# A change to a kernel

A Trainium2 kernel in raw Bass. Each change is traced through the code before it is run; then its result is given, and at the end why.

## The inputs

From the reference program:

~~~python
D_MODEL = 1024
BATCH = 1
SEQ = 512
DEPTH = 1
DEC_BATCH = 8
DEC_SEQ = 8
PAST_LEN = 4096
PAGE_SIZE = 128
N_META = 16
NORM_EPS = 1e-6
CONV_A_DIM = D_MODEL
CONV_A_W = 3
SSD_INNER = 2 * D_MODEL
SSD_HEADDIM = 64
SSD_HEADS = SSD_INNER // SSD_HEADDIM
SSD_STATE = 128
SSD_GROUPS = 4
SSD_HPG = SSD_HEADS // SSD_GROUPS
SSD_CONV_W = 4
SSD_CONV_DIM = SSD_INNER + 2 * SSD_GROUPS * SSD_STATE
SSD_CHUNK = 128
IN_DIM = 3 * CONV_A_DIM + SSD_INNER + SSD_CONV_DIM + SSD_HEADS + 2 * D_MODEL
PEER_HEADS = 8
N_KEYS = 128
N_EXPERTS = N_KEYS * N_KEYS
PEER_TOPK = 16
PEER_QDIM = 256
PEER_HALF = PEER_QDIM // 2
PEER_BLOCK = 256
kernel_name = 'hybrid_shortconv_ssd_peer_step'
_drawn_inputs = setup_inputs
def setup_inputs(seed: int = 0) -> dict:
    key = jax.random.key(seed)
    ks = jax.random.split(key, 32)
    f32 = jnp.float32
    nrm = lambda k, shape, scale: jax.random.normal(k, shape, f32) * scale
    dt_init = jnp.exp(jax.random.uniform(ks[10], (DEPTH, SSD_HEADS), f32, math.log(1e-3), math.log(1e-1)))
    return {
        'x_prompt': nrm(ks[0], (BATCH, SEQ, D_MODEL), 1.0),
        'x_sample': nrm(ks[1], (DEC_BATCH, DEC_SEQ, D_MODEL), 1.0),
        'state_conv_a': nrm(ks[2], (DEPTH, DEC_BATCH, CONV_A_W - 1, CONV_A_DIM), 1.0),
        'state_conv_ssd': nrm(ks[3], (DEPTH, DEC_BATCH, SSD_CONV_W - 1, SSD_CONV_DIM), 1.0),
        'state_ssm': nrm(ks[4], (DEPTH, DEC_BATCH, SSD_HEADS, SSD_HEADDIM, SSD_STATE), 0.1),
        'meta_tokens': nrm(ks[5], (N_META, D_MODEL), 1.0),
        'norm_mix_w': 1.0 + nrm(ks[6], (DEPTH, D_MODEL), 0.02),
        'w_in': nrm(ks[7], (DEPTH, D_MODEL, IN_DIM), D_MODEL ** -0.5),
        'conv_a_w': nrm(ks[8], (DEPTH, CONV_A_W, CONV_A_DIM), CONV_A_W ** -0.5),
        'w_a_out': nrm(ks[9], (DEPTH, CONV_A_DIM, D_MODEL), CONV_A_DIM ** -0.5),
        'ssd_conv_w': nrm(ks[11], (DEPTH, SSD_CONV_W, SSD_CONV_DIM), SSD_CONV_W ** -0.5),
        'ssd_conv_b': nrm(ks[12], (DEPTH, SSD_CONV_DIM), 0.01),
        'ssd_dt_bias': dt_init + jnp.log(-jnp.expm1(-dt_init)),
        'ssd_a_log': jnp.log(jax.random.uniform(ks[13], (DEPTH, SSD_HEADS), f32, 1.0, 16.0)),
        'ssd_d': 1.0 + nrm(ks[14], (DEPTH, SSD_HEADS), 0.1),
        'ssd_norm_w': 1.0 + nrm(ks[15], (DEPTH, SSD_INNER), 0.02),
        'w_ssd_out': nrm(ks[16], (DEPTH, SSD_INNER, D_MODEL), SSD_INNER ** -0.5),
        'w_o': nrm(ks[17], (DEPTH, D_MODEL, D_MODEL), D_MODEL ** -0.5),
        'norm_ffn_w': 1.0 + nrm(ks[18], (DEPTH, D_MODEL), 0.02),
        'peer_w_q': nrm(ks[19], (DEPTH, D_MODEL, PEER_HEADS * PEER_QDIM), D_MODEL ** -0.5),
        'peer_sub_keys': nrm(ks[20], (DEPTH, PEER_HEADS, 2, N_KEYS, PEER_HALF), PEER_HALF ** -0.5),
        'peer_u': nrm(ks[21], (DEPTH, N_EXPERTS, D_MODEL), D_MODEL ** -0.5),
        'peer_v': nrm(ks[22], (DEPTH, N_EXPERTS, D_MODEL), PEER_HEADS ** -0.5),
        'norm_final_w': 1.0 + nrm(ks[23], (D_MODEL,), 0.02),
    }
def setup_inputs(seed=0):
    import zlib
    import numpy as np
    out = dict(_drawn_inputs(seed))
    spreads = {}
    factors = {'ssd_conv_b': 3.666, 'ssd_norm_w': 8.775, 'norm_final_w': 24.361, 'norm_ffn_w': 12.853}
    for name, (base, spread) in spreads.items():
        noise = np.random.default_rng([zlib.crc32(name.encode()), seed]).standard_normal(out[name].shape)
        drawn = base * np.exp(spread * noise) if base else spread * noise
        out[name] = __import__('jax').numpy.asarray(drawn.astype(out[name].dtype))
    for name, factor in factors.items():
        out[name] = (out[name] * factor).astype(out[name].dtype)
    return out
~~~

## The kernel

This version passes the check below. Parts that the changes do not touch are left out, as marked.

~~~python
from contextlib import ExitStack
import concourse.bass as bass
from concourse import mybir
ALU = mybir.AluOpType
ACT = mybir.ActivationFunctionType
AX = mybir.AxisListType
F32 = mybir.dt.float32
F32R = mybir.dt.float32r
U32 = mybir.dt.uint32
P = 128
D = 1024
KT = D // P
N_META, SEQ = 16, 512
DEC_B, DEC_L = 8, 8
TP = N_META + SEQ
TS = DEC_B * DEC_L
T = TP + TS
HF = T // 2
HP = TP - HF
EPS = 1e-6
HEADS, HEADDIM, STATE = 32, 64, 128
GROUPS, HPG = 4, 8
GW = HPG * HEADDIM
XT = 2 * D // P
CT = XT + 2 * GROUPS
HA, HS = 2, 3
LA = HA + TP + DEC_B * (HA + DEC_L)
LS = HS + TP + DEC_B * (HS + DEC_L)
CHUNKS = [(0, N_META)] + [(N_META + P * c, P) for c in range(SEQ // P)] + [(TP, TS)]
NC = len(CHUNKS)
PH, NKEYS, TOPK = 8, 128, 16
TT = [(t, min(P, T - t)) for t in range(0, T, P)]
TB = 16
NB = T // TB
GI = 8
NG = NKEYS // GI
# ... lines 37 to 62 stand in the diff
    with ExitStack() as ctx:
        def at(name, off, shape, dt=F32):
            n = 4
            for s in shape[1:]:
                n *= s
            assert base + off + n <= end, (name, off + n, end - base)
            return nc.alloc_sbuf_tensor_at(name, shape, dt, offset=base + off)
        def sem(name):
            return ctx.enter_context(nc.semaphore(name))
        TW = 4 * T
        LSB, LAB = ((4 * w + 31) // 32 * 32 for w in (LS, LA))
# ... lines 74 to 81 left out
        ident = const("ident", [P, P])
# ... lines 83 to 87 left out
        ones = const("ones", [P, P])
# ... lines 89 to 93 left out
        news = const("news", [P, CT, 1 + DEC_B, HS])
        R_HT = pos[0]
        R_RING = R_HT + 2 * KT * TW
        R_XS = R_RING + (RAW + 4) * 4 * D
        R1 = R_XS + XT * TW
        R_TMP = R1 + 2 * KT * TW
        R_X = R_TMP + 18400
# ... lines 101 to 108 stand in the diff
        w_hi = at("w_hi", R_RING + RAW * 4 * D, [P, 2, D], F32R)
        w_lo = at("w_lo", R_RING + (RAW + 2) * 4 * D, [P, 2, D], F32R)
        x = at("x", R_X, [P, KT, T])
        xs = at("xs", R_XS, [P, XT, T])
        bc = at("bc", R1, [P, 2 * GROUPS, T])
        tmp = [at(f"tmp{i}", R_TMP + i * TW, [P, T]) for i in range(7)]
        sq, hf, var, inv, nw = tmp[0:2], tmp[2:4], tmp[4], tmp[5], tmp[6]
# ... lines 116 to 119 left out
        def scr(name, shape):
            n = 4
            for s in shape[1:]:
                n *= s
            r = at(name, spos[0], shape)
            spos[0] += (n + 31) // 32 * 32
            return r
        dq = scr("dq", [P, T])
        sp = [at(f"sp{i}", R_C + i * TW, [HEADS, T]) for i in range(4)]
        reset = scr("reset", [HEADS, T])
        dqT = scr("dqT", [P, NC, P])
        NE = NC - 1 + DEC_B
        bde = scr("bde", [HEADS, HEADS, NE])
        dend = scr("dend", [P, HEADS, NE])
        bd = scr("bd", [HEADS, HPG, P])
        wT = scr("wT", [P, HPG, P])
        xdt = scr("xdt", [P, GW])
        xde = scr("xde", [P, GW])
        ysb = scr("ysb", [P, GW])
        state = scr("state", [P, GROUPS, GW])
        bT = scr("bT", [P, P])
        cbm = scr("cbm", [P, P])
        bTm = scr("bTm", [TS, DEC_B, P])
# ... lines 143 to 160 stand in the diff
        def tk(name, shape, dt=F32):
            n = 4
            for s in shape[1:]:
# ... lines 164 to 166 left out
            assert tpos[0] <= R_X
# ... lines 168 to 192 left out
        ps = ctx.enter_context(nc.psum_tensor("ps", [P, 8, 512], F32))
        acc = [ps[:, 0:2, 0:HF], ps[:, 2:4, 0:HF]]
        ssp = ps[:, 4:6, 0:HF]
        S0, S1, S2, S3 = (ps[:, 4 + i, :] for i in range(4))
# ... lines 197 to 199 left out
        s_w = sem("weights_split")
        s_unit = sem("unit_used")
        s_accf = [sem("acc0_read"), sem("acc1_read")]
# ... lines 203 to 208 left out
        s_sq = sem("squares_ready")
        s_ss = sem("squares_summed")
        s_var = sem("variance_ready")
# ... lines 212 to 220 left out
        s_ds = sem("decays_ready")
        s_de = sem("decay_exp_done")
        s_dT = sem("decays_transposed")
        s_dTs = sem("decays_copied")
        s_bd = sem("head_rows_ready")
# ... lines 226 to 230 left out
        s_ysb = sem("chunk_output_ready")
        s_st = sem("chunk_states")
        s_state = sem("state_updated")
        s_yT = sem("output_turned")
        s_y2 = sem("output_merged")
        s_pl = sem("sample_state_loaded")
# ... lines 237 to 250 stand in the diff
        s_n = sem("group_normed_split")
        s_mf = sem("merge_ready")
        s_mhi = sem("merge_hi")
# ... lines 254 to 279 left out
        s_out = sem("states_stored")
        block = ctx.enter_context(nc.Block())
        def halves(a):
            return a.rearrange("p (a t) -> p a t", a=2)
        def pieces(a, line, h):
            tail = line[:, h + TP:].rearrange("p (b r) -> p b r", b=DEC_B)
            return [(a[:, 0, :], line[:, h:h + HF]), (a[:, 1, 0:HP], line[:, h + HF:h + TP]),
                    (a[:, 1, HP:HF].rearrange("p (b r) -> p b r", b=DEC_B), tail[:, :, h:])]
        def sample_view(a):
# ... lines 289 to 296 stand in the diff
        def _(sp_):
            sp_.dma_start(x[:], xT).then_inc(s_x, 16)
            sp_.dma_start(col[:], cols).then_inc(s_in, 16)
# ... lines 300 to 302 left out
            for n in range(RAW):
                sp_.dma_start(raw[:, n, :], units[n]).then_inc(ld[n], 16)
            def stream(n, r):
                sp_.wait_ge(s_w, n - RAW + 1)
                sp_.dma_start(raw[:, r, :], units[bass.ds(n, 1)].rearrange("a p k -> (a p) k")).then_inc(ld[r], 16)
# ... lines 308 to 310 left out
            for n in range(UNITS // RAW * RAW, UNITS):
                sp_.wait_ge(s_w, n - RAW + 1)
                sp_.dma_start(raw[:, n % RAW, :], units[n]).then_inc(ld[n % RAW], 16)
        @block.gpsimd
        def _(pool):
            chain = [0]
            def link(ins):
                chain[0] += 1
                ins.then_inc(s_pc, 1)
                pool.wait_ge(s_pc, chain[0])
# ... lines 321 to 340 left out
            def split_unit(r, s, landed, used, hi_done):
                pool.wait_ge(ld[r], landed)
                if used is not None:
                    pool.wait_ge(s_unit, used)
                pool.sem_inc(s_wbeg, 1)
                pool.tensor_scalar(w_hi[:, s, :], raw[:, r, :], 1.0, 1.0, ALU.mult, ALU.mult).then_inc(s_whi, 1)
                pool.wait_ge(s_whi, hi_done)
                pool.tensor_tensor(w_lo[:, s, :], raw[:, r, :], w_hi[:, s, :].bitcast(F32), ALU.subtract)\
                    .then_inc(s_w, 1)
# ... lines 350 to 353 left out
                    split_unit(r, r % 2, i * 16 + 16, i * RAW + r - 1, i * RAW + r + 1)
            for n in range(UNITS // RAW * RAW, UNITS):
                split_unit(n % RAW, n % 2, 16 * (n // RAW + 1), n - 1, n + 1)
# ... lines 357 to 372 stand in the diff
                for u in range(units_):
                    pe.wait_ge(s_w, n + u + 1)
                    unit(n + u, L, mov_hi, mov_lo, u * KT, u == 0, u == units_ - 1)
            def square_sums(r):
                for k in range(KT):
                    pe.wait_ge(s_sq, KT * r + k + 1)
                    for h in range(2):
                        last = mm(ssp[:, h, :], ones[:], sq[k % 2][:, h * HF:(h + 1) * HF],
                                  start=k == 0, stop=k == KT - 1)
                    last.then_inc(s_ss, 1)
# ... lines 383 to 398 stand in the diff
                for g in range(GROUPS):
                    s = c * GROUPS + g
                    ch = slice(t0, t0 + n)
                    Bg, Cg = bc[:, g, ch], bc[:, GROUPS + g, ch]
                    pe.wait_ge(s_bd, s + 1)
                    if s:
                        pe.wait_ge(s_y2, s)
                        pe.wait_ge(s_state, s)
                    else:
                        pe.wait_ge(s_dTs, NC + 1)
                    for hh in range(2):
                        mm((S1, S2)[hh][0:n, 0:4 * n].rearrange("p (h q) -> p h q", h=4), ones[0:HEADS, 0:n],
                           bd[:, 4 * hh:4 * hh + 4, 0:n], start=True, stop=True)
                    mm(S0[0:n, 0:n], Bg, Cg, start=True, stop=True)
                    pe.transpose(S0[0:n, P:2 * P], Bg, ident[:])
# ... lines 414 to 419 stand in the diff
                                  xdt[0:n, h * HEADDIM:(h + 1) * HEADDIM], start=True, stop=True)
                    if sample:
                        pe.wait_ge(s_pl, 16 * (g + 1))
                        cmf = cm[:].rearrange("p b r -> p (b r)")
                        for b in range(DEC_B):
                            last = mm(S2[0:n, :], cmf[:, b * TS:(b + 1) * TS], prev[:, b, :],
                                      start=b == 0, stop=b == DEC_B - 1)
                    elif c:
                        last = mm(S2[0:n, :], Cg, state[:, g, :], start=True, stop=True)
                    last.then_inc(s_y, 1)
                    if sample:
                        pe.wait_ge(s_ysb, s + 1)
                        for b in range(DEC_B):
                            k = g * DEC_B + b
                            if b >= 2:
                                pe.wait_ge(s_snew, k - 1)
                            mm((S3, S1)[b % 2], bTm[:, b, :], xde[0:n, :], start=True, stop=True)\
# ... lines 437 to 469 stand in the diff
            pe.wait_ge(s_m, KT)
            for j in range(KT):
                tile(U_WO + j, L_WO + j, m_hi, m_lo)
            for k in range(KT):
                pe.wait_ge(s_sq, KT + XT + k + 1)
                for h in range(2):
                    last = mm(ssp[:, h, :], ones[:], sq[k % 2][:, h * HF:(h + 1) * HF],
                              start=k == 0, stop=k == KT - 1)
                last.then_inc(s_ss, 1)
# ... lines 479 to 481 left out
            pe.wait_ge(s_q, N_WQ)
            pe.wait_ge(s_key, 16)
            L0 = U_PEER - L_SHIFT
            def unit_pair(m, half, mov):
                for b in range(2):
                    par = (L0 + b) % 2
                    pe.wait_ge(s_w, U_PEER + b + 1 + m)
                    pe.wait_ge(s_accf[par], (L0 + b) // 2 + half)
                    unit(None, None, mov[0], mov[1], slot=(U_PEER + b) % 2, par=par)
            def scores(tt):
                t0, n = TT[tt]
                for i in range(2 * PH):
                    last = mm(ps[0:n, 4 + i // 4, i % 4 * P:(i % 4 + 1) * P], q[:, i, t0:t0 + n],
                              key_sb[:, i, :], start=True, stop=True)
                last.then_inc(s_sc, 1)
            h_all = (g_hi, g_lo)
            scores(0)
            for tt, (t0, n) in enumerate(TT):
# ... lines 500 to 510 left out
                for i in range(3):
                    last = pe.transpose(S0[:, i * P:i * P + n], pick[0:n, i, :], ident[0:n, 0:n])
                last.then_inc(s_pkT, 1)
            def gates(b, par, first):
# ... lines 515 to 517 left out
                for j in range(TB):
                    last = mm(ps[:, 4 + j // 4, j % 4 * P:(j % 4 + 1) * P], oh_g[:, par, j, :],
                              oh_2[:, par, j, :], start=True, stop=True)
                last.then_inc(s_gm, 1)
# ... lines 522 to 541 left out
            for k in range(KT):
                pe.wait_ge(s_sq, 2 * KT + XT + k + 1)
                for h in range(2):
                    last = mm(ssp[:, h, :], ones[:], sq[k % 2][:, h * HF:(h + 1) * HF],
                              start=k == 0, stop=k == KT - 1)
                last.then_inc(s_ss, 1)
        @block.scalar
        def _(act):
            chain = [0]
            def link(ins):
                chain[0] += 1
                ins.then_inc(s_ac, 1)
                act.wait_ge(s_ac, chain[0])
            def squares(q0):
                for k in range(KT):
                    if k >= 2:
                        act.wait_ge(s_ss, q0 + k - 1)
                    act.activation(sq[k % 2][:], x[:, k, :], ACT.Square).then_inc(s_sq, 1)
            def hi_parts(r, out):
                for k in range(KT):
                    act.wait_ge(s_hf, r * KT + k + 1)
                    act.activation(out[:, k, :], hf[k % 2][:], ACT.Copy).then_inc(s_hhi, 1)
            act.wait_ge(s_x, 16)
            squares(0)
            act.wait_ge(s_var, 1)
# ... lines 567 to 569 left out
            act.wait_ge(s_unit, 1)
            act.activation(halves(sp[0][:]), acc[0][0:HEADS], ACT.Identity, bias=hd[:, 0:1])
            act.activation(halves(sp[1][:]), acc[0][0:HEADS], ACT.Abs, bias=hd[:, 0:1]).then_inc(s_accf[0], 1)
            act.wait_ge(s_accf[0], 1)
            act.activation(sp[2][:], sp[1][:], ACT.Exp, scale=-1.0).then_inc(s_spe, 1)
            act.activation(hd[:, 2:3], hd[:, 1:2], ACT.Exp).then_inc(s_spe, 1)
            act.wait_ge(s_sp, 1)
            act.activation(dq[64:96, :], dq[0:32, :], ACT.Exp).then_inc(s_de, 1)
            act.activation(sp[3][:], sp[2][:], ACT.Exp).then_inc(s_de, 1)
            for j in range(CT + 1):
                if j < CT:
# ... lines 581 to 587 left out
                    act.wait_ge(s_unit, n + 1)
                    ps_ = pieces(acc[n % 2], line, HS)
                    act.activation(ps_[0][1], ps_[0][0], ACT.Copy)
                    act.activation(ps_[1][1], ps_[1][0], ACT.Copy)
                    act.activation(ps_[2][1], ps_[2][0], ACT.Copy).then_inc(s_accf[n % 2], 1)
                if j:
                    i = j - 1
                    act.wait_ge(s_cv, i + 1)
                    cv = cv_s[i % 2]
                    dst = xs[:, i, :] if i < XT else bc[:, i - XT, :]
# ... lines 598 to 609 stand in the diff
                    s = c * GROUPS + g
                    if sample:
                        if g:
                            act.wait_ge(s_snew, DEC_B * g)
                            act.dma_start(ssm_s[:, g - 1], prev[:]).then_inc(s_po, 16)
                            act.wait_ge(s_po, 16 * g)
                        act.dma_start(prev[:], ssm_in[:, g]).then_inc(s_pl, 16)
# ... lines 617 to 671 stand in the diff
                    act.wait_ge(s_nf, j + 1)
                    act.activation(n_hi[:, j, :], hf[j % 2][:], ACT.Copy).then_inc(s_nhi, 1)
            for j in range(KT):
                act.wait_ge(s_mf, j + 1)
                act.activation(m_hi[:, j, :], ma[:, j, :], ACT.Copy).then_inc(s_mhi, 1)
# ... lines 677 to 679 left out
            act.wait_ge(s_var, 2 + GROUPS)
# ... lines 681 to 684 left out
            for j in range(N_WQ):
                n, L = U_WQ + j, U_WQ - L_SHIFT + j
                act.wait_ge(s_unit, n + 1)
                link(act.activation(halves(q[:, j, :]), acc[L % 2], ACT.Copy))
                act.sem_inc(s_accf[L % 2], 1)
                act.sem_inc(s_q, 1)
            L0 = U_PEER - L_SHIFT
            def gelu(m, half, b, first=False):
                par = (L0 + b) % 2
                if not first:
                    act.wait_ge(s_as[b], half * 16)
                act.wait_ge(s_unit, U_PEER + 1 + m)
                act.activation(halves(ge[b][:]), acc[par], ACT.Gelu).then_inc(s_accf[par], 1)
                act.wait_ge(s_accf[par], (L0 + b) // 2 + 1 + half)
# ... lines 699 to 720 left out
            def gates_out(b, par, stored):
                act.wait_ge(s_gm, b + 1)
                if stored is not None:
                    act.wait_ge(s_gs[par], stored)
                act.activation(gt[:, par].rearrange("p i t -> p t i"),
                               ps[:, 4:8, :].rearrange("p a (t i) -> p (a t) i", i=P),
                               ACT.Copy).then_inc(s_gt, 1)
                act.wait_ge(s_gt, b + 1)
                act.dma_start(gate_dram[:, :, bass.ds(b, 1)].rearrange("g p a i t -> p g (a i t)"),
                              gt[:, par].rearrange("p (g i) t -> p g (i t)", g=NG))\
                    .then_inc(s_gs[par], 16)
# ... lines 732 to 752 left out
            def hi_part(g, u, par):
                act.wait_ge(s_pm, g * GI + u + 1)
                act.activation(p_hi[par][:, u, :], abuf[:, u // 4, u % 4, :], ACT.Copy).then_inc(s_phi, 1)
# ... lines 756 to 780 left out
            act.wait_ge(s_var, 3 + GROUPS)
# ... lines 782 to 785 left out
            act.wait_ge(s_out, 48)
# ... lines 787 to 789 left out
        def _(dve):
            chain = [0]
            def link(ins):
                chain[0] += 1
# ... lines 794 to 802 stand in the diff
                link(tt_(nw[:], nw[:], var[:], ALU.mult))
                link(ts_(nw[:], nw[:], -0.5, 1.5, ALU.mult, ALU.add))
                link(tt_(inv[:], inv[:], nw[:], ALU.mult))
            def normed(r, w, out_lo, out_hi):
                for k in range(KT + 1):
                    if k < KT:
                        if k >= 2:
                            dve.wait_ge(s_h, r * KT + k - 1)
                        stt(hf[k % 2][:], x[:, k, :], c_(w, k), inv[:], ALU.mult, ALU.mult).then_inc(s_hf, 1)
# ... lines 812 to 855 left out
            dve.sem_inc(s_ds, 1)
            dve.sem_inc(s_sp, 1)
            for j in range(CT):
                line, cv = line_s[j % 2], cv_s[j % 2]
                W = LS - HS
                dve.wait_ge(s_accf[(U_XBC + j) % 2], (U_XBC + j) // 2 + 1)
# ... lines 862 to 864 left out
                link(stt(cv[:, 0:W], line[:, 1:W + 1], c_("cs", 4 * j + 1), cv[:, 0:W], ALU.mult, ALU.add))
                link(stt(cv[:, 0:W], line[:, 2:W + 2], c_("cs", 4 * j + 2), cv[:, 0:W], ALU.mult, ALU.add))
# ... lines 867 to 872 stand in the diff
                sample = c == NC - 1
                mask = smask[:].rearrange("p b r -> p (b r)") if sample else causal[0:n, 0:n]
                for g in range(GROUPS):
                    s = c * GROUPS + g
                    hs = slice(g * HPG, (g + 1) * HPG)
# ... lines 878 to 886 stand in the diff
                    cq = ps[0:n, 5:7, 0:4 * n].rearrange("p a (h q) -> p a h q", h=4)
                    ck = dqT[0:n, c, g * HPG:(g + 1) * HPG].rearrange("p (a h) -> p a h", a=2)\
                        .unsqueeze(3).to_broadcast([n, 2, 4, n])
                    tt_(seg[0:n, :, 0:n].rearrange("p (a h) q -> p a h q", a=2), cq, ck, ALU.subtract)\
                        .then_inc(s_seg, 1)
                    tt_(cbm[0:n, 0:n], S0[0:n, 0:n], mask, ALU.mult)
                    xg = S3[0:n, :].rearrange("p (h w) -> p h w", h=HPG)
                    tt_(xdt[0:n, :].rearrange("p (h w) -> p h w", h=HPG), xg, per_head(1, HEADDIM), ALU.mult)
                    if sample:
                        tt_(bTm[:], S0[0:n, P:2 * P].unsqueeze(1).to_broadcast([n, DEC_B, P]),
                            rowmask[:].unsqueeze(2).to_broadcast([n, DEC_B, P]), ALU.mult)
                    else:
                        dve.tensor_copy(bT[0:n, :], S0[0:n, P:2 * P])
                    link(tt_(xde[0:n, :].rearrange("p (h w) -> p h w", h=HPG), xg, per_head(3, HEADDIM), ALU.mult))
# ... lines 901 to 906 stand in the diff
                                 S2[0:n, :].rearrange("p (h w) -> p h w", h=HPG), per_head(2, HEADDIM), ALU.mult))
                        tt_(ysb[0:n, :], ysb[0:n, :], S1[0:n, :], ALU.add).then_inc(s_ysb, 1)
                    else:
                        dve.tensor_copy(ysb[0:n, :], S1[0:n, :]).then_inc(s_ysb, 1)
                    def decay(e):
                        return dend[:, hs, e:e + 1].to_broadcast([P, HPG, HEADDIM])
                    if sample:
# ... lines 914 to 920 left out
                        dve.sem_inc(s_state, 1)
# ... lines 922 to 932 left out
                    for j in range(4):
                        xj = xs[:, 4 * g + j, t0:t0 + n]
                        last = stt(xj, xj, c_("dd", 4 * g + j), S0[:, j * n:(j + 1) * n], ALU.mult, ALU.add)
                    last.then_inc(s_y2, 1)
# ... lines 937 to 989 stand in the diff
                tt_(ma[:, j, :], ma[:, j, :], mt[j % 2][:], ALU.add).then_inc(s_mf, 1)
                dve.wait_ge(s_mhi, j + 1)
                tt_(m_lo[:, j, :], ma[:, j, :], m_hi[:, j, :].bitcast(F32), ALU.subtract).then_inc(s_m, 1)
            dve.wait_ge(s_xr, 16)
            for j in range(KT):
                L = L_WO + j
                dve.wait_ge(s_unit, U_WO + j + 1)
                link(tt_(halves(x[:, j, :]), halves(x[:, j, :]), acc[L % 2], ALU.add))
                dve.sem_inc(s_accf[L % 2], 1)
                dve.sem_inc(s_x1, 1)
            rsqrt(1.0 / D, 2 * KT + XT, 2 + GROUPS)
            normed(1, "ffn", g_lo, g_hi)
            def top16(vals, idx, src, src2, rows):
                for i in range(rows):
                    last = dve.max(vals[:, i, 0:8], src[:, i, :])
                link(last)
                for i in range(rows):
                    dve.max_index(idx[:, i, 0:8], vals[:, i, 0:8], src[:, i, :])
                    last = dve.match_replace(src2[:, i, :], vals[:, i, 0:8], src[:, i, :], LOWEST)
                link(last)
                for i in range(rows):
                    last = dve.max(vals[:, i, 8:16], src2[:, i, :])
                link(last)
                for i in range(rows):
                    last = dve.max_index(idx[:, i, 8:16], vals[:, i, 8:16], src2[:, i, :])
                link(last)
            for tt, (t0, n) in enumerate(TT):
                dve.wait_ge(s_scs, tt + 1)
                top16(top[0:n], topi[0:n], sc[0:n], sc2[0:n], 2 * PH)
                dve.sem_inc(s_scf, 1)
# ... lines 1020 to 1040 left out
                for i, eq in enumerate((cand, cand2)):
                    e4 = eq[0:n].rearrange("p h (k j) -> p h k j", j=TOPK)
                    tt_(e4, e4, keyf[:, :, i, :].unsqueeze(2).to_broadcast(shape), ALU.mult).then_inc(s_dc, 1)
# ... lines 1044 to 1053 left out
                tt_(pick[0:n, 2, :].rearrange("p (h k) -> p h k", h=PH), best[0:n],
                    sm[0:n, 1, :].unsqueeze(2).to_broadcast([n, PH, TOPK]), ALU.mult).then_inc(s_pk, 1)
            def one_hots(b, par, first, t):
# ... lines 1057 to 1060 left out
                for j in range(TB):
                    last = ts_(oh_g[:, par, j, :], iota[:], pickT[:, 0, t(j, 1)], pickT[:, 2, t(j, 1)],
                               ALU.is_equal, ALU.mult)
                last.then_inc(s_oh, 1)
# ... lines 1065 to 1073 left out
            def group(g, par, add):
                for u in range(GI):
# ... lines 1076 to 1084 left out
                    tt_(p_lo[par][:, u, :], a, p_hi[par][:, u, :].bitcast(F32), ALU.subtract).then_inc(s_p, 1)
            def add_tile(g, u):
                p_ = (L0 + u) % 2
                dve.wait_ge(s_unit, g * KT + (U_PEER + NKEYS + u + 1))
                tt_(halves(x[:, u, :]), halves(x[:, u, :]), acc[p_], ALU.add).then_inc(s_x2, 1)
                dve.wait_ge(s_x2, g * KT + u + 1)
                dve.sem_inc(s_accf[p_], 1)
# ... lines 1092 to 1103 left out
def inputs_of(x_prompt, x_sample, state_conv_a, state_conv_ssd, state_ssm, meta_tokens, norm_mix_w, w_in,
# ... lines 1105 to 1107 left out
    A = lambda a: np.asarray(a)
    tokens = np.concatenate([A(meta_tokens), A(x_prompt)[0], A(x_sample).reshape(TS, D)], 0)
    xT = np.ascontiguousarray(tokens.reshape(T, KT, P).transpose(2, 1, 0))
    def tiles(w):
        return w.reshape(KT, P, -1, P).transpose(2, 1, 0, 3).reshape(-1, P, D)
    wi = A(w_in)[0]
    o = np.cumsum([0, D, D, D, 2 * D, CT * P, HEADS, D, D])
    aB, aC, aX, z, xbc, dt, ga, gb = (wi[:, o[i]:o[i + 1]] for i in range(8))
    dt_p = np.zeros((D, P), wi.dtype)
    dt_p[:, :HEADS] = dt
    units = np.empty((UNITS, P, D), wi.dtype)
# ... lines 1119 to 1129 stand in the diff
    units[U_WQ:U_PEER] = tiles(A(peer_w_q)[0])
    uu = A(peer_u)[0].reshape(NKEYS, NKEYS, KT, P).transpose(1, 3, 2, 0).reshape(NG, GI, P, D)
    vv = A(peer_v)[0].reshape(NKEYS, NG, GI, KT, P).transpose(1, 3, 0, 2, 4).reshape(NG, KT, P, D)
    e = units[U_PEER:].reshape(2 * NG, GI, P, D)
    e[:NG], e[NG:] = uu, vv
    keys = np.ascontiguousarray(A(peer_sub_keys)[0].transpose(3, 0, 1, 2).reshape(P, 2 * PH, NKEYS))
# ... lines 1136 to 1170 left out
~~~

## The check

Each version is built for the chip and then run in the instruction-level simulator with its race detector on. The run must end, and the outputs must be finite and agree with the reference within bounds. A version can fail by a data race, a semaphore race, a deadlock, NaN or inf, wrong values, a read of memory that it has not written, or a refusal by the build. The simulator fills memory that was never written with NaN and refuses most reads of bytes that still belong to an earlier tile.

## Change 1, to the kernel above

~~~diff
--- before.py
+++ after.py
@@ -37,26 +37,30 @@
 LOWEST = -3.0e38
 M_TOP = 8 * len(TT)
 M_GATE = M_TOP + 2 * NB
-N_DT, N_XBC, N_A, N_AO, N_GB, N_Z, N_SO, N_WO, N_WQ = 1, CT, 3 * KT, 2 * KT, KT, XT, 2 * KT, KT, 2 * KT
+N_DT, N_XBC, N_A, N_Z, N_GB, N_GA, N_AO, N_SO, N_WO, N_WQ = 1, CT, 3 * KT, XT, KT, KT, KT, 2 * KT, KT, 2 * KT
 U_DT = 0
 U_XBC = U_DT + N_DT
 U_A = U_XBC + N_XBC
-U_AO = U_A + N_A
-U_GB = U_AO + N_AO
-U_Z = U_GB + N_GB
-U_SO = U_Z + N_Z
+U_Z = U_A + N_A
+U_GB = U_Z + N_Z
+U_GA = U_GB + N_GB
+U_AO = U_GA + N_GA
+U_SO = U_AO + N_AO
 U_WO = U_SO + N_SO
 U_WQ = U_WO + N_WO
 U_PEER = U_WQ + N_WQ
 UNITS = U_PEER + 2 * NKEYS
+SPILL = U_GA - U_A
 L_WO = U_SO + KT
 L_SHIFT = U_WO - L_WO
+TURN0 = 4
 RAW = 4
 COLS = dict(mix=0, ffn=8, fin=16, ca=24, cs=48, cb=144, sn=168, dd=184)
 NCOLS = 200
 def trunk(nc, xT, units, keys, cols, heads, hist_a, hist_s, ssm_in,
           yT, new_a, new_s, ssm_p, ssm_s):
     gate_dram = nc.dram_tensor("gate_scratch", [NG, P, NB, GI, TB], F32).ap()
+    spill = nc.dram_tensor("parked_tiles", [SPILL, P, T], F32).ap()
     act_dram = nc.dram_tensor("activation_scratch", [NKEYS, P, T], F32).ap()
     base = ((nc.sbuf_base + 63) // 64) * 64
     end = nc.sbuf_usable_end
@@ -101,8 +105,8 @@
         R_MA = R_X + KT * TW
         h_hi = at("h_hi", R_HT, [P, KT, T], F32R)
         h_lo = at("h_lo", R_HT + KT * TW, [P, KT, T], F32R)
-        m_hi = at("m_hi", R_HT, [P, KT, T], F32R)
-        m_lo = at("m_lo", R_HT + KT * TW, [P, KT, T], F32R)
+        m_hi = at("m_hi", R1, [P, KT, T], F32R)
+        m_lo = at("m_lo", R1 + KT * TW, [P, KT, T], F32R)
         g_hi = at("g_hi", R_HT, [P, KT, T], F32R)
         g_lo = at("g_lo", R_HT + KT * TW, [P, KT, T], F32R)
         raw = at("raw", R_RING, [P, RAW, D])
@@ -143,18 +147,18 @@
         cm = scr("cm", [P, DEC_B, TS + DEC_L])
         seg = at("seg", R_C, [P, HPG, P])
         prev = scr("prev", [P, DEC_B, GW])
+        stage = [scr(f"stage{i}", [P, T]) for i in range(2)]
         v_hi = at("v_hi", R1, [P, KT, T], F32R)
         v_lo = at("v_lo", R1 + KT * TW, [P, KT, T], F32R)
         line_a = at("line_a", R_TMP, [P, LA])
         cv_a = at("cv_a", R_TMP + LAB, [P, LA])
-        c_sb = at("c_sb", R_TMP + 2 * LAB, [P, T])
-        v_f = at("v_f", R_TMP + 2 * LAB + TW, [P, T])
-        bra = [at(f"bra{i}", R_TMP + i * TW, [P, T]) for i in range(2)]
-        sga = [at(f"sga{i}", R_TMP + (2 + i) * TW, [P, T]) for i in range(2)]
+        v_f = at("v_f", R_TMP + 2 * LAB, [P, T])
+        cxb = [at("cxb0", R_X + 4 * TW, [P, 3, T]), at("cxb1", R_TMP + 4 * TW, [P, 3, T])]
         ma = at("ma", R_MA, [P, KT, T])
         sgb = at("sgb", R_X, [P, KT, T])
         n_hi = at("n_hi", R_XS, [P, XT, T], F32R)
-        n_lo = at("n_lo", R1, [P, XT, T], F32R)
+        zb = [at(f"zb{i}", R_X + 4 * i * TW, [P, 4, T]) for i in range(2)]
+        n_lo = at("n_lo", R_HT, [P, XT, T], F32R)
         mt = [at(f"mt{i}", R_TMP + i * TW, [P, T]) for i in range(2)]
         q = at("q", R_XS, [P, 2 * PH, T])
         tpos = [R1]
@@ -237,14 +241,13 @@
         s_sst = sem("sample_state_product")
         s_snew = sem("sample_state_updated")
         s_po = sem("sample_state_stored")
-        s_cc = sem("c_ready")
+        s_parked = [sem("parked0"), sem("parked1")]
+        s_cxb = [sem("cxb_loaded0"), sem("cxb_loaded1")]
+        s_zl = [sem("silu_z_loaded0"), sem("silu_z_loaded1")]
+        s_gbl = [sem("gate_b_loaded0"), sem("gate_b_loaded1")]
         s_vf = sem("v_ready")
         s_vhi = sem("v_hi_ready")
         s_v = sem("v_split")
-        s_bra = sem("branch_a_gated_inputs")
-        s_ma = sem("branch_a_merged")
-        s_gb = sem("gate_b_ready")
-        s_z = sem("silu_z_ready")
         s_gz = sem("gated_ready")
         s_nf = sem("group_normed_ready")
         s_nhi = sem("group_normed_hi")
@@ -289,8 +292,6 @@
             return a.rearrange("p (b r) -> p b r", b=DEC_B)
         def line_out(cv, h):
             return sample_view(cv[:, h + TP:])[:, :, 0:DEC_L]
-        def sz(j):
-            return hf[j % 2]
         def c_(name, i):
             return col[:, COLS[name] + i:COLS[name] + i + 1]
         @block.sync
@@ -357,16 +358,23 @@
         @block.tensor
         def _(pe):
             mm = pe.matmul
-            def unit(n, L, mov_hi, mov_lo, k0=0, start=True, stop=True, slot=None, par=None):
+            def unit(n, L, mov_hi, mov_lo, k0=0, start=True, stop=True, slot=None, par=None,
+                     ks=(0, KT)):
                 s = n % 2 if slot is None else slot
                 a = acc[L % 2 if par is None else par]
-                for k in range(KT):
+                for k in range(*ks):
                     wh, wl = (w[:, s, k * P:(k + 1) * P] for w in (w_hi, w_lo))
                     for i, (w, m) in enumerate(((wh, mov_hi), (wh, mov_lo), (wl, mov_hi))):
                         for h in range(2):
                             last = mm(a[:, h, :], w, m[:, k0 + k, h * HF:(h + 1) * HF],
                                       start=start and k == 0 and i == 0, stop=stop and k == KT - 1 and i == 2)
-                last.then_inc(s_unit, 1)
+                if ks[1] == KT:
+                    last.then_inc(s_unit, 1)
+            def part(n, k0, k1):
+                if k0 == 0:
+                    pe.wait_ge(s_accf[n % 2], n // 2)
+                    pe.wait_ge(s_w, n + 1)
+                unit(n, n, h_hi, h_lo, ks=(k0, k1))
             def tile(n, L, mov_hi, mov_lo, units_=1):
                 if L >= 2:
                     pe.wait_ge(s_accf[L % 2], L // 2)
@@ -383,16 +391,19 @@
             pe.wait_ge(s_c, 1)
             square_sums(0)
             pe.wait_ge(s_h, KT)
-            for n in range(U_DT, U_A):
+            for n in range(U_DT, U_A + 1):
                 tile(n, n, h_hi, h_lo)
-            pe.wait_ge(s_ds, 1)
-            for c, (t0, n) in enumerate(CHUNKS):
-                if c:
+                c = n - U_XBC - TURN0
+                if c == 0:
+                    pe.wait_ge(s_ds, 1)
+                elif 0 < c <= NC:
                     pe.wait_ge(s_dTs, c)
-                pe.transpose(S0[0:n, 0:P], dq[:, t0:t0 + n], ident[:]).then_inc(s_dT, 1)
-            pe.wait_ge(s_dTs, NC)
-            mm(S0[:, 0:HEADS * NE], ones[0:HEADS, :], bde[:].rearrange("p h e -> p (h e)"),
-               start=True, stop=True).then_inc(s_dT, 1)
+                if 0 <= c < NC:
+                    t0, w = CHUNKS[c]
+                    pe.transpose(S0[0:w, 0:P], dq[:, t0:t0 + w], ident[:]).then_inc(s_dT, 1)
+                elif c == NC:
+                    mm(S0[:, 0:HEADS * NE], ones[0:HEADS, :], bde[:].rearrange("p h e -> p (h e)"),
+                       start=True, stop=True).then_inc(s_dT, 1)
             pe.wait_ge(s_xbc, CT)
             for c, (t0, n) in enumerate(CHUNKS):
                 sample = c == NC - 1
@@ -414,6 +425,8 @@
                     for j in range(4):
                         last = pe.transpose(S3[0:n, j * P:(j + 1) * P], xs[:, 4 * g + j, ch], ident[:])
                     last.then_inc(s_pre, 1)
+                    beside = U_A + 1 + 2 * s
+                    part(beside, 0, KT)
                     pe.wait_ge(s_wT, s + 1)
                     for h in range(HPG):
                         last = mm(S1[0:n, h * HEADDIM:(h + 1) * HEADDIM], wT[0:n, h, 0:n],
@@ -437,33 +450,30 @@
                                 .then_inc(s_sst, 1)
                     else:
                         mm(S3, bT[0:n, :], xde[0:n, :], start=True, stop=True).then_inc(s_st, 1)
-                        pe.wait_ge(s_ysb, s + 1)
+                    if beside + 1 < U_GA:
+                        part(beside + 1, 0, KT // 2)
+                    pe.wait_ge(s_ysb, s + 1)
                     for j in range(4):
                         last = pe.transpose(S0[:, j * n:(j + 1) * n], ysb[0:n, j * P:(j + 1) * P],
                                             ident[0:n, 0:n])
                     last.then_inc(s_yT, 1)
-            for n in range(U_A, U_AO):
+                    if beside + 1 < U_GA:
+                        part(beside + 1, KT // 2, KT)
+            for n in range(U_GA, U_AO):
                 tile(n, n, h_hi, h_lo)
-            for i in range(KT):
-                n = U_AO + 2 * i
-                if i == 0:
-                    pe.wait_ge(s_v, KT)
+            pe.wait_ge(s_v, KT)
+            for g in range(GROUPS):
+                n = U_AO + 2 * g
                 tile(n, n, v_hi, v_lo)
-                tile(n + 1, n + 1, h_hi, h_lo)
-            for n in range(U_GB, U_Z):
-                tile(n, n, h_hi, h_lo)
-            for j in range(XT + 1):
-                if j < XT:
-                    tile(U_Z + j, U_Z + j, h_hi, h_lo)
-                if j:
-                    i = j - 1
-                    pe.wait_ge(s_sq, KT + i + 1)
-                    if i % 4 == 0 and i:
-                        pe.wait_ge(s_var, 1 + i // 4)
+                for j in range(4 * g, 4 * g + 4):
+                    pe.wait_ge(s_sq, KT + j + 1)
+                    if j % 4 == 0 and g:
+                        pe.wait_ge(s_var, 1 + g)
                     for h in range(2):
-                        last = mm(ssp[:, h, :], ones[:], sq[i % 2][:, h * HF:(h + 1) * HF],
-                                  start=i % 4 == 0, stop=i % 4 == 3)
+                        last = mm(ssp[:, h, :], ones[:], sq[j % 2][:, h * HF:(h + 1) * HF],
+                                  start=j % 4 == 0, stop=j % 4 == 3)
                     last.then_inc(s_ss, 1)
+                tile(n + 1, n + 1, v_hi, v_lo)
             pe.wait_ge(s_n, XT)
             for j in range(KT):
                 tile(U_SO + 2 * j, U_SO + j, n_hi, n_lo, 2)
@@ -598,12 +608,25 @@
                     act.activation(dst[:, 0:TP], cv[:, 0:TP], ACT.Silu, bias=c_("cb", i))
                     act.activation(sample_view(dst[:, TP:]), line_out(cv, HS), ACT.Silu, bias=c_("cb", i))\
                         .then_inc(s_xbc, 1)
-            for c, (t0, n) in enumerate(CHUNKS):
-                act.wait_ge(s_dT, c + 1)
-                act.activation(dqT[0:n, c, :], S0[0:n, 0:P], ACT.Copy).then_inc(s_dTs, 1)
-            act.wait_ge(s_dT, NC + 1)
-            act.activation(dend[:].rearrange("p h e -> p (h e)"), S0[:, 0:HEADS * NE], ACT.Copy)\
-                .then_inc(s_dTs, 1)
+                c = j - TURN0
+                if 0 <= c < NC:
+                    w = CHUNKS[c][1]
+                    act.wait_ge(s_dT, c + 1)
+                    act.activation(dqT[0:w, c, :], S0[0:w, 0:P], ACT.Copy).then_inc(s_dTs, 1)
+                elif c == NC:
+                    act.wait_ge(s_dT, NC + 1)
+                    act.activation(dend[:].rearrange("p h e -> p (h e)"), S0[:, 0:HEADS * NE], ACT.Copy)\
+                        .then_inc(s_dTs, 1)
+            def park(n):
+                b = n - U_A
+                if b >= 2:
+                    act.wait_ge(s_parked[b % 2], 16 * (b // 2))
+                act.wait_ge(s_unit, n + 1)
+                f = ACT.Copy if n < U_Z else ACT.Silu if n < U_GB else ACT.Sigmoid
+                act.activation(halves(stage[b % 2][:]), acc[n % 2], f).then_inc(s_accf[n % 2], 1)
+                act.wait_ge(s_accf[n % 2], n // 2 + 1)
+                act.dma_start(spill[b], stage[b % 2][:]).then_inc(s_parked[b % 2], 16)
+            park(U_A)
             for c, (t0, n) in enumerate(CHUNKS):
                 sample = c == NC - 1
                 for g in range(GROUPS):
@@ -617,55 +640,53 @@
                     act.wait_ge(s_seg, s + 1)
                     link(act.activation(seg[0:n, :, 0:n], seg[0:n, :, 0:n], ACT.Relu, scale=-1.0))
                     act.activation(seg[0:n, :, 0:n], seg[0:n, :, 0:n], ACT.Exp, scale=-1.0).then_inc(s_exp, 1)
+                    for m in range(U_A + 1 + 2 * s, min(U_A + 3 + 2 * s, U_GA)):
+                        park(m)
                 if c == NC - 2:
                     act.wait_ge(s_state, (NC - 1) * GROUPS)
                     act.dma_start(ssm_p, state[:]).then_inc(s_out, 16)
             act.wait_ge(s_snew, DEC_B * GROUPS)
             act.dma_start(ssm_s[:, GROUPS - 1], prev[:]).then_inc(s_po, 16)
             act.dma_start(new_s, news[:]).then_inc(s_out, 16)
+            for b in range(2):
+                act.wait_ge(s_parked[b], 16 * SPILL // 2)
+            act.wait_ge(s_y2, NC * GROUPS)
+            act.wait_ge(s_po, 16 * GROUPS)
+            act.wait_ge(s_out, 32)
+            def load_cxb(i):
+                act.dma_start(cxb[i % 2][:], spill[3 * i:3 * i + 3].rearrange("a p t -> p a t"))\
+                    .then_inc(s_cxb[i % 2], 16)
+            def load_z(g):
+                z0 = U_Z - U_A + 4 * g
+                act.dma_start(zb[g % 2][:], spill[z0:z0 + 4].rearrange("a p t -> p a t")).then_inc(s_zl[g % 2], 16)
+            load_cxb(0)
+            load_cxb(1)
+            load_z(0)
             for i in range(KT):
-                n = U_A + 3 * i
-                act.wait_ge(s_unit, n + 1)
-                if i == 0:
-                    act.wait_ge(s_y2, NC * GROUPS)
-                    act.wait_ge(s_po, 16 * GROUPS)
-                    act.wait_ge(s_out, 32)
-                else:
-                    act.wait_ge(s_v, i)
-                act.activation(halves(c_sb[:]), acc[n % 2], ACT.Copy).then_inc(s_accf[n % 2], 1)
                 act.wait_ge(s_vf, i + 1)
                 act.activation(v_hi[:, i, :], v_f[:], ACT.Copy).then_inc(s_vhi, 1)
+                if i + 2 < KT:
+                    load_cxb(i + 2)
+                elif i == KT - 2:
+                    load_z(1)
+                n = U_GA + i
+                act.wait_ge(s_unit, n + 1)
+                act.activation(halves(ma[:, i, :]), acc[n % 2], ACT.Sigmoid).then_inc(s_accf[n % 2], 1)
             act.wait_ge(s_v, KT)
             act.dma_start(new_a, newa[:]).then_inc(s_out, 16)
-            for i in range(KT):
-                n = U_AO + 2 * i
-                if i >= 2:
-                    act.wait_ge(s_ma, i - 1)
-                act.wait_ge(s_unit, n + 1)
-                act.activation(halves(bra[i % 2][:]), acc[n % 2], ACT.Copy).then_inc(s_accf[n % 2], 1)
-                act.wait_ge(s_unit, n + 2)
-                act.activation(halves(sga[i % 2][:]), acc[(n + 1) % 2], ACT.Sigmoid)\
-                    .then_inc(s_accf[(n + 1) % 2], 1)
-            for i in range(KT):
-                n = U_GB + i
-                act.wait_ge(s_unit, n + 1)
-                act.activation(halves(sgb[:, i, :]), acc[n % 2], ACT.Sigmoid).then_inc(s_accf[n % 2], 1)
-            act.wait_ge(s_ma, KT)
-            def z_silu(j):
-                n = U_Z + j
-                if j % 4 == 0 and j:
-                    act.wait_ge(s_n, j)
-                act.wait_ge(s_unit, n + 1)
-                act.activation(halves(sz(j)[:]), acc[n % 2], ACT.Silu).then_inc(s_accf[n % 2], 1)
-            def z_square(j):
-                act.wait_ge(s_gz, j + 1)
-                if j >= 2:
-                    act.wait_ge(s_ss, KT + j - 1)
-                act.activation(sq[j % 2][:], xs[:, j, :], ACT.Square).then_inc(s_sq, 1)
             for g in range(GROUPS):
                 for j in range(4 * g, 4 * g + 4):
-                    z_silu(j)
-                    z_square(j)
+                    act.wait_ge(s_gz, j + 1)
+                    if j >= 2:
+                        act.wait_ge(s_ss, KT + j - 1)
+                    act.activation(sq[j % 2][:], xs[:, j, :], ACT.Square).then_inc(s_sq, 1)
+                if g + 2 < GROUPS:
+                    load_z(g + 2)
+                else:
+                    i0 = 4 * (g - 2)
+                    b0 = U_GB - U_A + i0
+                    act.dma_start(sgb[:, i0:i0 + 4, :], spill[b0:b0 + 4].rearrange("a p t -> p a t"))\
+                        .then_inc(s_gbl[g - 2], 16)
                 act.wait_ge(s_var, 2 + g)
                 act.activation(inv[:], var[:], ACT.Sqrt).then_inc(s_std, 1)
                 for j in range(4 * g, 4 * g + 4):
@@ -794,9 +815,11 @@
                 ins.then_inc(s_dc, 1)
                 dve.wait_ge(s_dc, chain[0])
             tt_, ts_, stt = dve.tensor_tensor, dve.tensor_scalar, dve.scalar_tensor_tensor
-            def rsqrt(scale, ss_done, std_done):
+            def rsqrt(scale, ss_done, std_done, between=None):
                 dve.wait_ge(s_ss, ss_done)
                 ts_(halves(var[:]), ssp, scale, EPS, ALU.mult, ALU.add).then_inc(s_var, 1)
+                if between:
+                    between()
                 dve.wait_ge(s_std, std_done)
                 link(dve.reciprocal(inv[:], inv[:]))
                 link(tt_(nw[:], inv[:], inv[:], ALU.mult))
@@ -867,6 +890,13 @@
                 dve.tensor_copy(news[:, j, 0, :], line[:, TP:HS + TP])
                 dve.tensor_copy(news[:, j, 1:, :], sample_view(line[:, HS + TP:])[:, :, DEC_L:])
                 stt(cv[:, 0:W], line[:, 3:W + 3], c_("cs", 4 * j + 3), cv[:, 0:W], ALU.mult, ALU.add).then_inc(s_cv, 1)
+            def head_rows(s):
+                t0, n = CHUNKS[s // GROUPS]
+                h0 = s % GROUPS * HPG
+                tt_(bd[:, :, 0:n], ident[0:HEADS, h0:h0 + HPG].unsqueeze(2).to_broadcast([HEADS, HPG, n]),
+                    dq[0:HEADS, t0:t0 + n].unsqueeze(1).to_broadcast([HEADS, HPG, n]), ALU.mult)\
+                    .then_inc(s_bd, 1)
+            head_rows(0)
             dve.wait_ge(s_dTs, NC + 1)
             dve.wait_ge(s_xbc, CT)
             for c, (t0, n) in enumerate(CHUNKS):
@@ -878,9 +908,6 @@
                     def per_head(i, w):
                         return dqT[0:n, c, i * 32 + g * HPG:i * 32 + (g + 1) * HPG].unsqueeze(2)\
                             .to_broadcast([n, HPG, w])
-                    tt_(bd[:, :, 0:n], ident[0:HEADS, hs].unsqueeze(2).to_broadcast([HEADS, HPG, n]),
-                        dq[0:HEADS, t0:t0 + n].unsqueeze(1).to_broadcast([HEADS, HPG, n]), ALU.mult)\
-                        .then_inc(s_bd, 1)
                     if sample:
                         dve.tensor_copy(cm[:, :, 0:DEC_L], sample_view(bc[:, GROUPS + g, TP:T]))
                     dve.wait_ge(s_pre, s + 1)
@@ -901,6 +928,8 @@
                     dve.wait_ge(s_exp, s + 1)
                     tt_(wT[0:n, :, 0:n], seg[0:n, :, 0:n],
                         cbm[0:n, 0:n].unsqueeze(1).to_broadcast([n, HPG, n]), ALU.mult).then_inc(s_wT, 1)
+                    if s + 1 < NC * GROUPS:
+                        head_rows(s + 1)
                     dve.wait_ge(s_y, s + 1)
                     if c:
                         link(tt_(ysb[0:n, :].rearrange("p (h w) -> p h w", h=HPG),
@@ -937,53 +966,47 @@
             dve.wait_ge(s_y2, NC * GROUPS)
             dve.memset(line_a[:, 0:HA], 0.0)
             for i in range(KT):
-                n = U_A + 3 * i
                 W = LA - HA
                 dve.tensor_copy(sample_view(line_a[:, HA + TP:])[:, :, 0:HA], hista[:, i])
-                dve.wait_ge(s_accf[n % 2], n // 2 + 1)
-                dve.wait_ge(s_unit, n + 2)
-                px = pieces(acc[(n + 1) % 2], line_a, HA)
-                cpc = [c_sb[:, 0:HF], c_sb[:, HF:TP], sample_view(c_sb[:, TP:T])]
-                tt_(px[0][1], px[0][0], cpc[0], ALU.mult)
-                tt_(px[1][1], px[1][0], cpc[1], ALU.mult)
-                tt_(px[2][1], px[2][0], cpc[2], ALU.mult).then_inc(s_accf[(n + 1) % 2], 1)
-                dve.wait_ge(s_accf[(n + 1) % 2], (n + 1) // 2 + 1)
+                C, X, B = (cxb[i % 2][:, a, :] for a in range(3))
+                dve.wait_ge(s_cxb[i % 2], 16 * (i // 2 + 1))
+                tt_(line_a[:, HA:HA + TP], C[:, 0:TP], X[:, 0:TP], ALU.mult)
+                link(tt_(sample_view(line_a[:, HA + TP:])[:, :, HA:], sample_view(C[:, TP:]),
+                         sample_view(X[:, TP:]), ALU.mult))
                 link(ts_(cv_a[:, 0:W], line_a[:, 0:W], c_("ca", 3 * i), None, ALU.mult))
                 link(stt(cv_a[:, 0:W], line_a[:, 1:W + 1], c_("ca", 3 * i + 1), cv_a[:, 0:W], ALU.mult, ALU.add))
                 link(stt(cv_a[:, 0:W], line_a[:, 2:W + 2], c_("ca", 3 * i + 2), cv_a[:, 0:W], ALU.mult, ALU.add))
                 dve.tensor_copy(newa[:, i, 0, :], line_a[:, TP:HA + TP])
                 dve.tensor_copy(newa[:, i, 1:, :], sample_view(line_a[:, HA + TP:])[:, :, DEC_L:])
-                dve.wait_ge(s_unit, n + 3)
-                a = acc[(n + 2) % 2]
-                vs = [v_f[:, 0:HF], v_f[:, HF:TP], sample_view(v_f[:, TP:T])]
-                co = [cv_a[:, 0:HF], cv_a[:, HF:TP], line_out(cv_a, HA)]
-                ao = [a[:, 0, :], a[:, 1, 0:HP], sample_view(a[:, 1, HP:HF])]
-                tt_(vs[0], ao[0], co[0], ALU.mult)
-                tt_(vs[1], ao[1], co[1], ALU.mult)
-                link(tt_(vs[2], ao[2], co[2], ALU.mult))
-                dve.sem_inc(s_accf[(n + 2) % 2], 1)
-                dve.sem_inc(s_vf, 1)
+                tt_(v_f[:, 0:TP], B[:, 0:TP], cv_a[:, 0:TP], ALU.mult)
+                tt_(sample_view(v_f[:, TP:]), sample_view(B[:, TP:]), line_out(cv_a, HA), ALU.mult)\
+                    .then_inc(s_vf, 1)
                 dve.wait_ge(s_vhi, i + 1)
                 tt_(v_lo[:, i, :], v_f[:], v_hi[:, i, :].bitcast(F32), ALU.subtract).then_inc(s_v, 1)
-            for i in range(KT):
-                n = U_AO + 2 * i
-                dve.wait_ge(s_accf[(n + 1) % 2], (n + 1) // 2 + 1)
-                dve.wait_ge(s_accf[n % 2], n // 2 + 1)
-                tt_(ma[:, i, :], bra[i % 2][:], sga[i % 2][:], ALU.mult).then_inc(s_ma, 1)
+            def gate_group(g):
+                dve.wait_ge(s_zl[g % 2], 16 * (g // 2 + 1))
+                for j in range(4):
+                    tt_(xs[:, 4 * g + j, :], xs[:, 4 * g + j, :], zb[g % 2][:, j, :], ALU.mult).then_inc(s_gz, 1)
+            def branch_a_out(i):
+                dve.wait_ge(s_unit, U_AO + i + 1)
+                tt_(halves(ma[:, i, :]), halves(ma[:, i, :]), acc[(U_AO + i) % 2], ALU.mult)\
+                    .then_inc(s_accf[(U_AO + i) % 2], 1)
+            gate_group(0)
             for g in range(GROUPS):
-                for j in range(4 * g, 4 * g + 4):
-                    n = U_Z + j
-                    dve.wait_ge(s_accf[n % 2], n // 2 + 1)
-                    tt_(xs[:, j, :], xs[:, j, :], sz(j)[:], ALU.mult).then_inc(s_gz, 1)
-                rsqrt(1.0 / GW, KT + 4 * g + 4, 2 + g)
+                branch_a_out(2 * g)
+                rsqrt(1.0 / GW, KT + 4 * g + 4, 2 + g, (lambda: gate_group(g + 1)) if g + 1 < GROUPS else None)
                 for j in range(4 * g, 4 * g + 4):
                     if j > 4 * g + 1:
                         dve.wait_ge(s_n, j - 1)
                     stt(hf[j % 2][:], xs[:, j, :], c_("sn", j), inv[:], ALU.mult, ALU.mult).then_inc(s_nf, 1)
                     dve.wait_ge(s_nhi, j + 1)
                     tt_(n_lo[:, j, :], hf[j % 2][:], n_hi[:, j, :].bitcast(F32), ALU.subtract).then_inc(s_n, 1)
+                    if j == 4 * g + 1:
+                        branch_a_out(2 * g + 1)
             for j in range(KT):
                 L = U_SO + j
+                if j % 4 == 0:
+                    dve.wait_ge(s_gbl[j // 4], 16)
                 dve.wait_ge(s_unit, U_SO + 2 * j + 2)
                 link(tt_(halves(mt[j % 2][:]), acc[L % 2], halves(sgb[:, j, :]), ALU.mult))
                 dve.sem_inc(s_accf[L % 2], 1)
@@ -1119,11 +1142,11 @@
     units[U_DT:U_XBC] = tiles(dt_p)
     units[U_XBC:U_A] = tiles(xbc)
     for i, w in enumerate((aC, aX, aB)):
-        units[U_A + i:U_AO:3] = tiles(w)
-    units[U_AO:U_GB:2] = tiles(A(w_a_out)[0])
-    units[U_AO + 1:U_GB:2] = tiles(ga)
-    units[U_GB:U_Z] = tiles(gb)
-    units[U_Z:U_SO] = tiles(z)
+        units[U_A + i:U_Z:3] = tiles(w)
+    units[U_AO:U_SO] = tiles(A(w_a_out)[0])
+    units[U_GA:U_AO] = tiles(ga)
+    units[U_GB:U_GA] = tiles(gb)
+    units[U_Z:U_GB] = tiles(z)
     so = A(w_ssd_out)[0].reshape(2, KT, P, KT, P).transpose(3, 0, 2, 1, 4).reshape(2 * KT, P, D)
     units[U_SO:U_WO] = so
     units[U_WO:U_WQ] = tiles(A(w_o)[0])
~~~

### Trace

1. Hunks, in order.
 - Constants: the units are renumbered and `SPILL`, `TURN0` and DRAM `spill` are added.
 - `m_hi/m_lo` move from R_HT to R1.
 - `stage`, `cxb` and `zb` are added, `n_lo` moves to R_HT, and `c_sb`, `bra`, `sga` go.
 - Semaphores `s_parked`, `s_cxb`, `s_zl`, `s_gbl` replace five old ones, and `sz` goes.
 - PE: `unit` gains `ks`, `part` is new, decay transposes move into the XBC loop, units run beside the SSD chunks, and branch A is interleaved with group norms.
 - ACT: `dqT/dend` copies move into the j loop; `park` and the loads are added.
 - DVE: `between`, `head_rows`, `gate_group`, `branch_a_out`.
 - Host: the units are refilled.

2. Numbers: U_XBC=1, U_A=25, U_Z=49, U_GB=65, U_GA=73, U_AO=81, U_SO=89, U_WO=105, U_WQ=113, U_PEER=129. The old list also sums to 129. SPILL=48, L_WO=97, L_SHIFT=8. The host fills 25..48 stepwise, z at 49..64, gb at 65..72, ga at 73..80 and a_out at 81..88. Every unit is filled, with matching widths.

3. Do the early transposes on bank 4 deadlock or collide? After `tile(5)`, c=0: PE waits `s_ds` 1 and writes S0. ACT at j=4 waits `s_dT` 1 and copies. PE at n=6 waits `s_dTs` 1. At n=11, c=6=NC: after `s_dTs` 6 PE writes the dend matmul, and ACT copies at j=10. ACT's j=10 also needs `s_cv` 10 from DVE, which needs nothing later from PE. The older ssp values on this bank were read by DVE before `s_ds`. Chunk s=0 waits `s_dTs` NC+1 before S0. No cycle and no collision.

4. Where do `dqT`, `dend` and `bd` lie relative to `line_s` and `cv_s`? They are now written while lines are live, and `head_rows(0)` precedes `dve.wait_ge(s_xbc, CT)`. Lines 116-119 hold those offsets and are left out, so aliasing cannot be tested.

5. Parts: `beside = 26 + 2s`; s=0 gives 26 and 27, s=10 gives 46 and 47, s=23 gives 72 only, since 73 is not below U_GA. Part 26 waits `s_accf[0]` 13: evens 0..24 give 13. Part 27 waits `s_accf[1]` 13: odds 1..25, the last from `park(25)`. Part 72 waits 36, with evens 0..70.
 ACT in s=0 parks 26 and then 27. Unit 27 finishes after PE's `s_ysb` wait, which needs DVE's wT, and that needs `s_exp`, already issued. No cycle.
 In the sample chunk ACT issues the `prev` load before seg, so PE's `s_pl` wait is served. ACT's `s_snew` wait at g=1 is for states PE produces before the second half part.

6. Is an accumulation group broken by the transposes between its halves? The group sits in banks 0-3 and the transposes write S0, bank 4. The Trainium skill's PSUM page says a first matmul clears its own bank × quadrants only. `start` is true only at k=0 and `stop` only at k=7. The weight slot is held because `s_unit` rises only when `ks[1] == KT`. Sound.

7. `park`: b=2 waits `s_parked[0]` 16 before refilling stage 0, and b=47 waits `s_parked[1]` 368. The DMA is issued after ACT waits on its own `s_accf[n % 2], n // 2 + 1`, so the bytes are written. The final waits are 16*48//2=384, which is 24 DMAs each. All spill reads follow.

8. `bd` reuse: `head_rows(s+1)` overwrites `bd` after DVE waited `s_pre` s+1, which PE raises after its bd matmuls; matmuls complete in order. 24 increments in all, PE waits s+1. Good.

9. `cxb`, in bytes (TW=2368, LAB=2464): line_a, cv_a, v_f end at 7296 from R_TMP; cxb1 covers 9472..16576 of 18400. cxb0 covers R_X+4TW..7TW. The first loads follow `s_y2` 24, `s_po`, `s_out` 32 and both parked counts, so scratch is dead. `load_cxb(i+2)` follows `s_vf` i+1, raised by the last DVE reader of that slot. At i=6 `load_z(1)` overwrites cxb0, whose last use is that same i=6. DVE's counts 16*(i//2+1) match.

10. DVE writes the head of `line_a` after `s_y2` alone, perhaps beside a pending stage or prev DMA. scr gives ascending addresses with `stage` after `prev`, but its start is hidden; the same bytes were written at this point before. Only `stage` is new, and it lies above everything else in scr. The rest of `line_a` waits `s_cxb`.

11. GA: tile 73 waits `s_accf[1]` 36 (odds to 71), 81 waits 40 (79), 82 waits 41 on parity 0 (80). `branch_a_out(0)` waits `s_unit` 82; PE had waited for the ma[0] increment before tile 75, so the sigmoid is ordered. Tile 83 waits for `branch_a_out(0)`, and 84 for `branch_a_out(1)`, which DVE runs at j=1 after unit 82. PE runs 82 after group 0's square sums, which need only `gate_group(0)`. No cycle; g=3 (87, 88) goes the same way.

12. Group norms: `between` runs `gate_group(g+1)` after var is read, so ACT's next `s_gz` is served. For g >= 1, PE's first sum of group g waits `s_var` 1+g, so ssp is free. `load_z(g+2)` follows `s_gz` 4g+4. The sgb halves land on zb0 after group 2 and zb1 after group 3; DVE waits `s_gbl[j//4]`. sq, hf and var overlay line_a, v_f and cxb1, all dead after `s_v` 8.

13. Moved tensors: `n_lo` is 16 TW in R_HT, exactly its size; h's last reader is unit 80, ordered before DVE through `s_ss`. `m_hi` overlays v, last read by unit 88, before any SO unit. `g_hi` overlays n_lo, last read by SO. Peer scratch begins at R1 (`tpos = [R1]`), now holding m until WO ends: does anything there get written before that? DVE's and ACT's printed peer writers come after `rsqrt` for ffn, so after all WO units. The key load is in left-out lines (PE waits `s_key`), so whether it lands on live m cannot be tested.

14. Later accf counts: the SO tile with L=89 waits 44 on parity 1, `branch_a_out(6)`; L=90 waits 45 on parity 0, `branch_a_out(7)`. The ma reads of the merge follow. L=97 and L=105 continue without a gap.

15. Space: `stage` adds 4736 bytes to scr; its start and `end` are hidden, so no total is formed.

16. Every printed count, slot and overlay closes. The riskiest new accesses are the m tensors in R1 and the early dqT, dend and bd writes, whose neighbours are partly unseen. Among printed ones it is `load_z(1)` over cxb0, closed by `act.wait_ge(s_vf, i + 1)`. The forecast is a pass, with a data race over a hidden overlay as the remaining risk.

Verdict before the run: it passes the check (chance of passing: 69 in 100).

### Result

The version passed the check.

## Why change 1 passed

A near version read memory that it had not written, or went out of bounds:

~~~text
RuntimeError: Attempt to read data for sbuf tensor seg_104 (id: 61) accessed memory that's potentially conflicting with
  - line_s0_81 (line 73, 
~~~

From that version to this one:

~~~diff
--- before.py
+++ after.py
@@ -641,6 +641,6 @@
                     link(act.activation(seg[0:n, :, 0:n], seg[0:n, :, 0:n], ACT.Relu, scale=-1.0))
                     act.activation(seg[0:n, :, 0:n], seg[0:n, :, 0:n], ACT.Exp, scale=-1.0).then_inc(s_exp, 1)
-                    for n in range(U_A + 1 + 2 * s, min(U_A + 3 + 2 * s, U_GA)):
-                        park(n)
+                    for m in range(U_A + 1 + 2 * s, min(U_A + 3 + 2 * s, U_GA)):
+                        park(m)
                 if c == NC - 2:
                     act.wait_ge(s_state, (NC - 1) * GROUPS)
~~~

The delicate place is ACT's SSD loop. `for c, (t0, n) in enumerate(CHUNKS)` makes `n` the row count of the chunk, and every group's `seg[0:n, :, 0:n]` uses it. The new parking loop sits inside the group loop. It keeps `n` intact because it is written `for m in range(U_A + 1 + 2 * s, min(U_A + 3 + 2 * s, U_GA)):` with `park(m)`; the `n` inside `park` is its own parameter.

The near version differs only in naming that variable `n`. Group 0 of chunk 0 starts with n = 16 and parks units 26 and 27, so Python leaves n = 27. Group 1 then makes ACT's Relu read `seg[0:27, :, 0:27]`, while DVE, with its own `n`, wrote only `seg[0:16, :, 0:16]`. The extra bytes still belong to an earlier tensor. The message says just that: a read of `seg_104` touches memory potentially conflicting with `line_s0_81`. That the reader is this Relu of s = 1 is likely; the printed part of the message does not name the instruction.

The deciding rule comes from the check and the message: most reads of bytes that still belong to an earlier tile are refused, as this one was. The rebinding of `n` follows from the code. The same care shows on PE, where the interleaved transposes use `t0, w = CHUNKS[c]`, and `part` takes its own `n`.

The trace in hindsight. The forecast was right. Steps 5 to 14 decided it by closing the counts, slots and overlays, but none tested the variable that the near version broke. Step 5 ran "ACT in s=0 parks 26 and then 27" without asking what `n` holds at s = 1; step 16 ranked `load_z(1)` over cxb0 as the riskiest printed access.

Two statements in the trace are false, and neither changes the forecast. Step 10 says that the rest of `line_a` waits `s_cxb`, but the copy of `hista[:, i]` into the sample part of `line_a` stands before `dve.wait_ge(s_cxb[i % 2], 16 * (i // 2 + 1))`, so for i = 0 it too follows `s_y2` alone; the old code wrote these bytes at the same point. Step 12 says that `between` runs after var is read, but it runs after DVE has read `ssp` and written `var`; ACT's Sqrt may read `var` later, which does no harm because `gate_group` writes only `xs`.

Steps 4, 10, 13 and 15 left doubts on omitted lines: the place of `dqT`, `dend` and `bd` beside the lines, the start of scr, the key load over live m, and the space total. The pass settles these for the build and the simulator, not for the chip.

To carry over. When a loop is inserted inside an unrolled Python loop whose variable sizes operands, check that the new loop variable does not rebind it, by tracing the second inner trip (here group 1) as well as the first.
